# A change to a kernel

A Trainium2 kernel in Tile. Each change is traced through the code before it is run; then its result is given, and at the end why.

## The inputs

From the reference program:

~~~python
D_MODEL = 1024
BATCH = 1
SEQ = 2048
DEPTH = 2
DEC_BATCH = 1
DEC_SEQ = 64
PAST_LEN = 256
CHUNK = 64
HEAD_DIM = 64
N_HEADS_A = 16
N_KV_A = 2
WINDOW_A = 128
PAST_CHUNKS_A = WINDOW_A // CHUNK
N_HEADS_B = 16
PAST_CHUNKS_B = 8
REL_CLIP_B = 128
T5_BUCKETS = 32
T5_MAX_DIST = 128
WIDTH_A = N_HEADS_A * HEAD_DIM
WIDTH_B = N_HEADS_B * HEAD_DIM
IN_A = 2 * WIDTH_A + 2 * N_KV_A * HEAD_DIM
IN_B = 2 * WIDTH_B + 2 * N_HEADS_B * HEAD_DIM
EPS = 1e-6
NEG_INF = -1e30
kernel_name = 'hybrid_streaming_swa_sink_chunkband_step'
_drawn_inputs = setup_inputs
def setup_inputs(seed: int = 0) -> dict:
    key = jax.random.key(seed)
    ks = jax.random.split(key, 20)
    f32 = jnp.float32
    la = min(WINDOW_A, PAST_LEN)
    lb = min(PAST_CHUNKS_B * CHUNK, PAST_LEN)
    nrm = lambda k, shape, s=1.0: (jax.random.normal(k, shape, f32) * s).astype(f32)
    return {
        'x_prompt': nrm(ks[0], (BATCH, SEQ, D_MODEL)),
        'x_sample': nrm(ks[1], (DEC_BATCH, DEC_SEQ, D_MODEL)),
        'cache_k_a': nrm(ks[2], (DEC_BATCH, la, N_KV_A, HEAD_DIM)),
        'cache_v_a': nrm(ks[3], (DEC_BATCH, la, N_KV_A, HEAD_DIM)),
        'cache_k_b': nrm(ks[4], (DEC_BATCH, lb, N_HEADS_B, HEAD_DIM)),
        'cache_v_b': nrm(ks[5], (DEC_BATCH, lb, N_HEADS_B, HEAD_DIM)),
        't5_table': nrm(ks[6], (T5_BUCKETS, N_HEADS_A), 0.3),
        'norm_a': 1.0 + nrm(ks[7], (D_MODEL,), 0.02),
        'w_in_a': nrm(ks[8], (D_MODEL, IN_A), D_MODEL ** -0.5),
        'q_norm_a': 1.0 + nrm(ks[9], (HEAD_DIM,), 0.02),
        'k_norm_a': 1.0 + nrm(ks[10], (HEAD_DIM,), 0.02),
        'sinks_a': nrm(ks[11], (N_HEADS_A,), 0.5),
        'w_out_a': nrm(ks[12], (WIDTH_A, D_MODEL), WIDTH_A ** -0.5),
        'norm_b': 1.0 + nrm(ks[13], (D_MODEL,), 0.02),
        'w_in_b': nrm(ks[14], (D_MODEL, IN_B), D_MODEL ** -0.5),
        'q_norm_b': 1.0 + nrm(ks[15], (HEAD_DIM,), 0.02),
        'k_norm_b': 1.0 + nrm(ks[16], (HEAD_DIM,), 0.02),
        'rel_bias_b': nrm(ks[17], (N_HEADS_B, 2 * REL_CLIP_B + 1), 0.3),
        'w_out_b': nrm(ks[18], (WIDTH_B, D_MODEL), WIDTH_B ** -0.5),
    }
def setup_inputs(seed=0):
    import zlib
    import numpy as np
    out = dict(_drawn_inputs(seed))
    spreads = {}
    factors = {'t5_table': 2.804,
     'norm_a': 2.834,
     'q_norm_a': 8.0,
     'sinks_a': 64.0,
     'norm_b': 2.726,
     'q_norm_b': 8.0,
     'rel_bias_b': 4.377}
    for name, (base, spread) in spreads.items():
        noise = np.random.default_rng([zlib.crc32(name.encode()), seed]).standard_normal(out[name].shape)
        drawn = base * np.exp(spread * noise) if base else spread * noise
        out[name] = __import__('jax').numpy.asarray(drawn.astype(out[name].dtype))
    for name, factor in factors.items():
        out[name] = (out[name] * factor).astype(out[name].dtype)
    return out
~~~

## The kernel

This version passes the check below. Parts that the changes do not touch are left out, as marked.

~~~python
import math
from contextlib import ExitStack
import concourse.bass as bass
import concourse.tile as tile
from concourse import mybir
from concourse.masks import make_identity
from concourse._compat import with_exitstack
F32 = mybir.dt.float32
F32R = mybir.dt.float32r
AF = mybir.ActivationFunctionType
ALU = mybir.AluOpType
AX = mybir.AxisListType
P = 128
D = 1024
KC = 8
SEQ = 2048
TS = 64
TOK = SEQ + TS
UT = 256
NU = SEQ // UT
NT = SEQ // P
NO = 8
OT = TOK // NO
HD = 64
CA = 128
CB = 256
EPS = 1e-6
BIG = 1e30
VL = 383
WB = 3
XB = 3
XR = 5
XN = 7
EARLY = 3
MORE = 4.7
WN = 15
WP = 5
AVG_A = 5.02
AL, AP_ = 0.7, 4
BL, BP_ = 1.8, 4
FR = 0.6
KEEP = [1, 1] + [0] * (NU - 1)
PACE_B = 2.45
PACE_S = 2.9
# ... lines 45 to 50 stand in the diff
    tc: tile.TileContext,
    x0: bass.AP,
    x0_rows: bass.AP,
    w_kv_a: bass.AP,
    w_qg_a: bass.AP,
    w_o_a: bass.AP,
    w_in_b: bass.AP,
    w_o_b: bass.AP,
    norms: bass.AP,
    qk_gain: bass.AP,
    k_gain_row: bass.AP,
    sinks: bass.AP,
    t5_table: bass.AP,
    t5_onehot: bass.AP,
    rel_rev: bass.AP,
    ckt_a: bass.AP,
    cv_a: bass.AP,
    ckt_b: bass.AP,
    cv_b: bass.AP,
# ... lines 70 to 75 stand in the diff
    vb_p: bass.AP,
    ka_s: bass.AP,
    va_s: bass.AP,
    kb_s: bass.AP,
    vb_s: bass.AP,
):
# ... lines 82 to 87 stand in the diff
    def const(shape, name, dt=F32):
# ... lines 89 to 95 stand in the diff
    scores_pool = [None]
    psum_a = psum_b = lambda tag, cols, bufs: psum(tag, cols, bufs, scores_pool[0])
    load = nc.sync.dma_start
    store = nc.sync.dma_start
    ident = const([P, P], "ident")
    make_identity(nc, ident)
    ones = const([P, 2], "ones")
    nc.vector.memset(ones, 1.0)
    mhalf = const([P, 16], "mhalf")
    nc.vector.memset(mhalf, -0.5)
    epst = const([P, 2], "epst")
    nc.vector.memset(epst, EPS)
    gain = const([P, 2, KC], "gain")
    load(gain, norms)
    qkg = const([P, 4], "qkg")
    qsc = const([P, 2], "qsc")
    ksc = const([P, 2], "ksc")
    kgr = const([P, 2, 2 * HD], "kgr")
# ... lines 114 to 116 left out
    held = {}
# ... lines 118 to 136 left out
    def bias_vectors_a():
        oh = held["oh"]
        ps = psum("tp", 512, 1)
        nc.tensor.matmul(ps[:16, :VL], tab[:32, :16], oh[:32, :VL], start=True, stop=True)
        held["va"] = va = t("row", [P, VL], 2)
        nc.vector.tensor_scalar(va[:16, :VL], ps[:16, :VL], -1.0, 1.0, op0=ALU.mult, op1=ALU.mult)
    def bias_vectors_b():
        held["vb"] = vb = t("res", [P, 2 * OT], 2)
        vr = t("res", [P, 2 * OT], 2)
        load(vr[:16, :257], rel_rev)
        nc.vector.memset(vb[:16, 0:127], 0.0)
        nc.vector.tensor_scalar(
            vb[:16, 127:383], vr[:16, 0:256], vr[:16, 0:1], -1.0, op0=ALU.subtract, op1=ALU.mult
        )
    def keep(layer):
        store(vec[layer], held[("va", "vb")[layer]][:16, :VL])
    def spread(layer, q):
        for h in range(4 * q, 4 * q + 4):
            row = t("row", [P, VL], 2)
            ld = load(row, vec[layer, h].partition_broadcast(P))
            st = store(skew[layer, h], row)
# ... lines 158 to 164 stand in the diff
            near = b
        else:
            b = BT[:, 640 * (head % 3) : 640 * (head % 3) + 640]
            near = b[:, 384:640]
            if head < 3:
                nc.gpsimd.memset(b[:, 0:384], 0.0)
        src = skew[layer, head, 0, 127:128]
        load(near, bass.AP(tensor=src.tensor, offset=src.offset, ap=[[VL - 1, P], [1, 256]]))
        nc.gpsimd.memset(near[0:64, 192:256], BIG)
        if layer == 0 or head < 3:
            nc.gpsimd.memset(b[64:128, 0:64], BIG)
        return b
    def spread_first():
        row = t("ph", [P, 6, 256], 2, F32R).bitcast(F32).rearrange("p a b -> p (a b)")[:, : 4 * VL]
        src = vec[0, 0]
        ld = load(
            row.rearrange("p (h v) -> p h v", v=VL),
            bass.AP(tensor=src.tensor, offset=src.offset, ap=[[0, P], [VL, 4], [1, VL]]),
# ... lines 183 to 187 left out
        load(b, bass.AP(tensor=src.tensor, offset=src.offset, ap=[[VL - 1, P], [P * VL, 4], [1, 256]]))
# ... lines 189 to 191 left out
    def copy_caches(i):
        dst, src, n = (
# ... lines 194 to 200 left out
    og = [dr.tile([P, KC, TOK], F32, tag=n, name=n) for n in ("oga", "ogb")]
    x1 = dr.tile([P, KC, TOK], F32, tag="x1", name="x1")
    xs = dr.tile([P, 2 * KC * TOK], F32, tag="xsa", name="xsa")
    xo = dr.tile([P, 4 * NU + 1, 8 * P], F32, tag="xo", name="xo")
    class Item:
        pass
    class Background:
        def __init__(self):
            self.queue, self.anchors, self.cost, self.lazy = [], {}, 0.0, False
        def put(self, cost, fn, urgent=False, lazy=False):
            it = Item()
            it.fn, it.cost, it.urgent = fn, cost, urgent
            if urgent:
                self.queue.insert(sum(q.urgent for q in self.queue), it)
            else:
                self.queue.append(it)
            self.cost += cost
            if not (self.lazy or lazy):
                self.run(it)
            return it
# ... lines 221 to 223 left out
        def run(self, it):
            if it.fn is None:
                return
            fn, it.fn = it.fn, None
            self.queue.remove(it)
            self.cost -= it.cost
            traced = nc.cur_bb.bb.instructions
            start = len(traced)
            fn()
            for x in traced[start:]:
                a = self.anchors.get(x.engine)
                if a is not None and self.lazy:
                    tc.add_manual_dep(
                        x, a.name,
                        mybir.DependencyInfo(mybir.DependencyClass.NoSync, mybir.DependencyReason.DATA),
                        reason="background",
                    )
        def drain(self, budget):
            while self.queue and budget > 0:
                budget -= self.queue[0].cost
                self.run(self.queue[0])
# ... lines 245 to 251 stand in the diff
            for c in range(KC // J):
                chunks.append((src[c // 2, :, J * (c % 2) : J * (c % 2 + 1), :], C, J, J * c))
        spare = 3 if len(specs) > 1 else 0
        def fetch():
            c = len(raws)
            if c < len(chunks):
                src, C, J, _ = chunks[c]
                if spare and c % 2 and c > WB:
                    raw = t("p", [P, 640], 3)[:, :512]
                else:
                    raw = t("wraw", [P, 512], WB)
                rv = raw.rearrange("p (k c) -> p k c", k=J)
                held["w"] = load(rv, src).ins
                raws.append(rv)
        def split(i, w):
# ... lines 267 to 272 stand in the diff
                    nc.scalar.copy(wh, rv)
                    nc.vector.tensor_tensor(wl, rv, wh.bitcast(F32), op=ALU.subtract)
                else:
                    for j in range(J):
                        s = gain[:, g, k0 + j : k0 + j + 1]
                        r = nc.scalar.activation(wh[:, j, :], rv[:, j, :], AF.Identity, scale=s)
                        if C == 256:
                            held["wh"] = r.ins
                        nc.vector.scalar_tensor_tensor(
                            wl[:, j, :], rv[:, j, :], s, wh[:, j, :].bitcast(F32),
                            op0=ALU.mult, op1=ALU.subtract,
                        )
                fetch()
            return fn
        ws, todo = [], []
        for i, (_, C, J, k0) in enumerate(chunks):
            if k0 == 0:
                ws.append([])
            w = Item()
            todo.append((i, w))
            for j in range(J):
                ws[-1].append((w, j))
        def emit(m=len(chunks)):
            while len(raws) < min(WB + spare, len(chunks)):
                fetch()
            for _ in range(min(m, len(todo))):
                i, w = todo.pop(0)
                w.item = bg.put(0.66, split(i, w), lazy=filler.n > 0)
        return ws, fetch, emit
    def weights_of(w, k):
# ... lines 303 to 308 stand in the diff
        v = xx[:, : 4 * T].rearrange("p (e k s) -> p e k s", e=2, k=2)
        return v[:, 0], v[:, 1]
    def load_act(src, o, T, squares=False, joint=False, lead=None, cache=None, cached=False):
        x = Item()
        x.parts, x.items, x.squares, x.sum = [], [], [], []
        raws = []
        def kept(c):
            return cache[:, o * 2 * KC + 4 * c * T : o * 2 * KC + 4 * (c + 1) * T]
        if cached:
            for c in range(4):
                xx = t("xx", [P, 4 * OT], XN, F32R)
                held["last"] = load(xx[:, : 4 * T].bitcast(F32), kept(c)).ins
                x.parts.append(parts_of(xx, T, joint))
            return x
        def fetch():
            c = len(raws)
            if c < 4:
                raw = t("xraw", [P, 2 * OT], XR)
                rv = raw[:, : 2 * T].rearrange("p (k s) -> p k s", k=2)
                held["last"] = load(rv, src[:, 2 * c : 2 * c + 2, o : o + T]).ins
                raws.append(rv)
        def split(c):
            def fn():
                if len(raws) <= c:
                    bg.run(x.squares[c - XB])
                rv = raws[c]
                xx = t("xx", [P, 4 * OT], XN, F32R)
                xh, xl = parts = parts_of(xx, T, joint)
                if joint:
                    nc.scalar.copy(xh[:, :, :T], rv)
                    nc.gpsimd.tensor_tensor(xh[:, :, T:], rv, xh[:, :, :T].bitcast(F32), op=ALU.subtract)
                else:
                    nc.scalar.copy(xh, rv)
                    nc.gpsimd.tensor_tensor(xl, rv, xh.bitcast(F32), op=ALU.subtract)
                x.parts.append(parts)
                if cache is not None:
                    store(kept(c), xx[:, : 4 * T].bitcast(F32))
                if not squares:
                    fetch()
            return fn
        def square(c):
            def fn():
                s2 = t("res", [P, 2 * OT], 2)[:, : 2 * T].rearrange("p (k s) -> p k s", k=2)
                sq = nc.scalar.activation(s2, raws[c], AF.Square)
                if lead is not None and c > 0:
                    behind(sq.ins, held["wh"])
                part = t("ev", [P, 256], 4)[:, : 2 * T if joint else T]
                nc.vector.tensor_tensor(part[:, :T], s2[:, 0], s2[:, 1], op=ALU.add)
                if x.sum:
                    nc.vector.tensor_tensor(x.sum[0][:, :T], x.sum[0][:, :T], part[:, :T], op=ALU.add)
                else:
                    x.sum.append(part)
                if joint and c == 3:
                    nc.vector.tensor_copy(x.sum[0][:, T:], x.sum[0][:, :T])
                fetch()
            return fn
        for _ in range(XB):
# ... lines 366 to 385 left out
    def add_squares(half, m, o, rv):
        s2 = [t("pa", [P, 384], 4)[:, :OT] for _ in range(2)]
        for k in range(2):
            nc.scalar.activation(s2[k], rv[:, k], AF.Square)
        def fn():
            if half or m == 3:
                nc.vector.tensor_tensor(s2[0], s2[0], s2[1], op=ALU.add)
            cut = (o // UT + 1) * UT
            for t0, t1 in ((o, cut), (cut, o + OT)):
                a, b = (s2[k][:, t0 - o : t1 - o] for k in range(2))
                acc = sums_of(t0, t1 - t0)
                if half or m == 3:
                    b = acc
                nc.vector.tensor_tensor(acc, a, b, op=ALU.add)
                if half == 1 and m == 3 and t0 == SEQ:
                    nc.vector.tensor_copy(sums_of(TOK, TS), sums_of(SEQ, TS))
        return fn
    def scales_of(t0, t1):
        ps = psum("o", 512, 1)
# ... lines 405 to 413 left out
    def token_scales(layer, unit, x, ps):
# ... lines 415 to 418 left out
        _, T, tiles = unit
# ... lines 420 to 433 left out
    def row_scales(unit):
        _, T, tiles = unit
        w = len(tiles)
        tt = tiles[0][0]
        acc = t("ms", [P, 4])
        for i, (_, t0, n) in enumerate(tiles):
            r0 = (tt + i) * P
            for h in range(2):
                raw = t("xraw", [P, 2 * OT], XR)
                for d in range(0, P, n):
                    load(raw[d : d + n, 0:512], x0_rows[r0 : r0 + n, 512 * h : 512 * h + 512])
                s2 = t("res", [P, 2 * OT], 2)
# ... lines 446 to 454 left out
    def project_b(e, n, xc, w, res):
        ps = psum("pj", 512, 2)
        for k in range(KC):
            wh, wl = weights_of(w, k)
# ... lines 459 to 466 left out
            else:
                xh, xl = (a[:, k % 4] for a in xc.op["A%d%d" % (e + 1, k // 4 + 1)])
# ... lines 469 to 477 left out
    def operand(xx):
        v = xx[:, : 8 * P].rearrange("p (e k s) -> p e k s", e=2, k=4)
        return v[:, 0], v[:, 1]
    def load_b(unit, hp):
        u, T, tiles = unit
        x = Item()
        x.op, x.items = {}, []
        def cached(n, i):
            xx = t("xx", [P, 4 * OT], XN, F32R)
# ... lines 487 to 492 left out
        if T == TS:
# ... lines 494 to 496 left out
            raw = t("xraw", [P, 2 * OT], XR)[:, :512].rearrange("p (k s) -> p k s", k=8)
            held["last"] = load(raw, x1[:, :, SEQ:TOK]).ins
            def fn():
                xx = t("xx", [P, 4 * OT], XN, F32R)
                x.joint = v = xx[:, : 8 * P].rearrange("p (k s) -> p k s", k=8)
                split(xx, v[:, :, :TS], v[:, :, TS:], raw, 4 * NU)
# ... lines 503 to 505 left out
        raw = {}
# ... lines 507 to 512 left out
        def part(n, src):
            def fn():
                xx = t("xx", [P, 4 * OT], XN, F32R)
                xh, xl = operand(xx)
                split(xx, xh, xl, raw[src], 4 * u + SLOT[n])
                x.op[n] = xh, xl
# ... lines 519 to 526 left out
    def project(tile_, xc, w, C, res, ps=None):
        tt, t0, n = tile_
        ps = ps or psum("pj", 512, 2)
        for k in range(KC):
            wh, wl = weights_of(w, k)
            xh, xl = xc.parts[k // 2]
# ... lines 533 to 539 left out
            else:
                xh, xl = (a[:, k % 2, t0 : t0 + n] for a in (xh, xl))
# ... lines 542 to 549 left out
    def evacuate(layer, tt, n, ps, C, G, b=None):
# ... lines 551 to 561 left out
        for dst, src in pieces:
# ... lines 563 to 569 left out
    def head_norm(n, src, whole=False):
        H = src.shape[1] // HD
        f = []
        def squares_whole():
            sq = t("sq", [P, 256], 2)
# ... lines 575 to 580 left out
        def squares():
            sq = t("sq", [P, 256], 2)
# ... lines 583 to 591 left out
        def scale():
            fv = f[0][:n, :H]
            sv = src.rearrange("p (h d) -> p h d", d=HD)
            nc.vector.tensor_tensor(sv, sv, fv.unsqueeze(2).to_broadcast([n, H, HD]), op=ALU.mult)
        return [bg.put(0.15 * H, squares_whole if whole else squares, True), bg.put(0.1 * H, scale, True)]
    def gate(n, g):
        def fn():
            W = g.shape[1]
            e = t("sq", [P, 256], 2)
            nc.scalar.activation(e[:n, :W], g, AF.Tanh, scale=0.5)
            nc.vector.scalar_tensor_tensor(g, e[:n, :W], 1.0, g, op0=ALU.add, op1=ALU.mult)
        return [bg.put(0.3, fn)]
    def split_v(n, src, vt):
        sv = src.rearrange("p (h d) -> p h d", d=HD)
        nc.scalar.copy(vt[:n, :, 0:HD], sv)
        nc.gpsimd.tensor_tensor(vt[:n, :, HD:P], sv, vt[:n, :, 0:HD].bitcast(F32), op=ALU.subtract)
    def store_kv(layer, n, kn, v, kdst, vdst):
        def fn():
            ko = t("sq", [P, 256], 2)[:, : 2 * HD]
            nc.gpsimd.tensor_tensor(ko[:n], kn, kgr[:n, layer, :], op=ALU.mult)
# ... lines 612 to 622 stand in the diff
            held["VB"] = t("VT", [P, NT, 2 * HD], 1), t("VS", [P, 3, 2 * HD], 1)
        return held["VB"]
    def split_to(dst_hi, dst_lo, src, scale=None):
        if scale is None:
            a = nc.scalar.copy(dst_hi, src)
            b = nc.vector.tensor_tensor(dst_lo, src, dst_hi.bitcast(F32), op=ALU.subtract)
        else:
            a = nc.scalar.activation(dst_hi, src, AF.Identity, scale=scale)
            b = nc.vector.scalar_tensor_tensor(
                dst_lo, src, scale, dst_hi.bitcast(F32), op0=ALU.mult, op1=ALU.subtract
            )
        return a, b
    def load_cache(ktsrc, vsrc, C, both):
        st = t("res", [P, 2 * OT], 2)
        raw, r2, rv = st[:, 0:256], st[:, 128:256], st[:, 256:512]
        load(raw[:, :C], ktsrc)
        if both:
            split_to(KSA[0:64, 0:C], KSA[64:128, 0:C], raw[0:64, :C])
            split_to(KSB[64:128, 0:C], KSB[0:64, 0:C], raw[64:128, :C])
        else:
            load(r2[0:64, :C], ktsrc[64:128, :])
            split_to(KSA[0:64, 0:C], KSA[64:128, 0:C], raw[0:64, :C])
            split_to(KSB[0:64, 0:C], KSB[64:128, 0:C], r2[0:64, :C])
        rvv = rv[:, : C].rearrange("p (c h d) -> p c h d", h=2, d=HD)
        load(rvv, vsrc)
        nt = C // P
        if both:
            nc.scalar.copy(value_tiles()[1][:, :nt], rvv.rearrange("p c h d -> p c (h d)"))
            return
        for c in range(nt):
            split_to(VS[:, c, :, 0:HD], VS[:, c, :, HD:P], rvv[:, c])
    def transpose(out, in_):
# ... lines 655 to 661 stand in the diff
    for q in Q2:
        zero(q[64:128])
    def low_queries():
        turn[0] += 1
        return Q2[turn[0] % 2]
    class Filler:
        def __init__(self):
            self.jobs, self.n, self.gen, self.done, self.total = [], -1, None, 0.0, 0.0
            self.attending = False
        def add(self, prefetch, weights, gen, early=True):
            j = Item()
            j.prefetch, j.weights, j.gen, j.early = prefetch, weights, gen, early
            self.jobs.append(j)
        def step(self):
            if self.gen is None:
# ... lines 677 to 699 left out
            if not self.attending:
                bg.drain(FR * c)
            return True
        def to(self, mark):
            while self.done < mark - 0.01 and self.step():
                pass
    filler = Filler()
    finished = {}
    def layer_a():
        items = []
        st = Item()
        st.w, st.x, st.bias, st.emit = {}, {}, {}, {}
        def add_unit(qd, place, unit):
# ... lines 713 to 719 left out
            def prefetch():
# ... lines 721 to 731 left out
            def weights(*m):
# ... lines 733 to 738 left out
            def take_kv(it, ps):
                tt, t0, n = it.tile
                last = u == NU
# ... lines 742 to 754 left out
            def both(gens):
                left, c = list(gens), [0.0] * len(gens)
# ... lines 757 to 764 left out
            def first():
# ... lines 766 to 783 left out
            def gen():
# ... lines 785 to 823 left out
        def keys(it):
# ... lines 825 to 827 left out
            tp = psum_a("sa", 512, 4)[:, :n]
# ... lines 829 to 841 left out
        def turned(it, done):
            tp = psum("tp", 512, 1)
# ... lines 844 to 870 left out
        def lows(it):
# ... lines 872 to 879 left out
        def scores(it):
# ... lines 881 to 891 left out
            K = (KA, KB)[kv]
            if u == NU:
                K = (KSA, KSB)[kv]
# ... lines 895 to 904 left out
            for h in range(4):
                if h % 2 == 0:
                    S = psum_a("sa", 512, 4)
# ... lines 908 to 952 left out
        def outputs(it):
# ... lines 954 to 956 left out
            O = psum("o", 512, 1)
# ... lines 958 to 995 left out
    def gate_t(GT, n):
        J = GT.shape[1]
        gt = t("gt", [P, 256], 1)
# ... lines 999 to 1001 left out
    def finish_pairs(Ov, gtv, n, dst):
        J = gtv.shape[1]
        o1 = t("o1", [P, 256])
# ... lines 1005 to 1011 left out
    def layer_b():
        its = []
        st = Item()
        st.w, st.x, st.bias, st.emit = {}, {}, {}, {}
        def add_unit(hp, unit):
# ... lines 1017 to 1020 left out
            last = u == NU
            cols = slice(2 * hp * HD, (2 * hp + 2) * HD)
            def prefetch():
# ... lines 1024 to 1027 left out
            def weights(*m):
# ... lines 1029 to 1035 left out
            def take_vg(e, v, g):
                tt, _, n = tiles[e]
# ... lines 1038 to 1041 left out
            def keep_kv(e, v):
                tt, _, n = tiles[e]
# ... lines 1044 to 1049 left out
            def gen():
# ... lines 1051 to 1056 left out
                gt = t("pb", [P, 256], 6).rearrange("p (e d) -> p e d", e=2)
# ... lines 1058 to 1072 left out
        def queries(it):
# ... lines 1074 to 1079 left out
            tp = psum("tp", 512, 1)
# ... lines 1081 to 1095 left out
            def low(hh, rows):
                def fn():
                    nc.vector.scalar_tensor_tensor(
                        q2[rows, hh, :T], qt[hh], qsc[rows, 1:2], q1[rows, hh, :T].bitcast(F32),
                        op0=ALU.mult, op1=ALU.subtract,
                    )
                    nc.vector.scalar_tensor_tensor(
                        kd[hh][halves[1 - hh]], kt[hh], gk[rows], kd[hh][rows].bitcast(F32),
                        op0=ALU.mult, op1=ALU.subtract,
                    )
                    nc.vector.tensor_copy(q1[halves[1 - hh], hh, :T], q1[rows, hh, :T].bitcast(F32))
                return fn
            it.todo = [bg.put(1.0, low(hh, rows), True) for hh, rows in enumerate(halves)]
        def scores(it, i, h):
# ... lines 1110 to 1114 left out
            last = u == NU
# ... lines 1116 to 1130 left out
            S = psum_b("sb", 1024, 2)
            rows = halves[h]
            o = 512 - near
            for c0, c1 in ((0, near), (near, nk)):
                if c0 == c1:
                    continue
                kk = K[:, k0 + c0 : k0 + c1]
                dst = S[:n, o + c0 : o + c1]
# ... lines 1139 to 1167 left out
        def values(it, i, h):
            u, T, tiles = it.unit
            last = u == NU
# ... lines 1171 to 1183 left out
            copy = (nc.scalar.copy, nc.vector.tensor_copy)[i]
# ... lines 1185 to 1193 left out
        def outputs(it):
            u, T, tiles = it.unit
            last = u == NU
            sizes = it.sizes
            O, gt = it.O, it.gt
# ... lines 1199 to 1201 left out
            else:
# ... lines 1203 to 1206 left out
                for kt in range(max(tb - 4, 0), ta + 1):
                    mm.append((vb[:, kt], kt - it.base, 0, UT))
                if ta < 4:
                    mm.append((vb[:, tb], tb - it.base, P, UT))
            for x, (v, c, q0, q1_) in enumerate(mm):
                for h, rows in enumerate(halves):
                    nc.tensor.matmul(
                        O[rows, q0:q1_], v[:, rows], it.pt[h][:, c, q0:q1_],
                        start=x == 0, stop=x == len(mm) - 1,
                        tile_position=(0, rows.start),
                    )
            o1 = t("o1", [P, 256])[:, :T]
            nc.vector.tensor_tensor(o1, O[:, :T], gt[:, 0], op=ALU.mult)
            store(og[1][:, it.hp, u * UT : u * UT + T], o1)
            finished[1, u] = finished.get((1, u), 0) + 1
        def pipeline():
            filler.attending = False
            bg.lazy = True
# ... lines 1225 to 1231 stand in the diff
            prev = pend = None
            for x, it in enumerate(its):
                heads = [(i, h) for h in range(2) for i in range(len(it.unit[2]))]
                c0 = filler.done
                end, near = c0 + (PACE_B if len(heads) == 4 else PACE_S) * len(heads), 1e9
                if x + 2 < len(its):
                    near = its[x + 2].mark
                    if len(its[x + 1].unit[2]) + len(its[x + 2].unit[2]) < 4:
                        near += MORE
                    end = max(its[x + 2].mark, min(end, its[x + 3].mark - 1.0 if x + 3 < len(its) else end))
                def goal(s):
                    filler.to(c0 + min((end - c0) * s / (2 * len(heads)), (near - c0) * s / NS))
                for y, (i, h) in enumerate(heads):
# ... lines 1245 to 1247 left out
                    bg.share(BL, BP_)
                    goal(2 * y + 1)
                    nxt = None
                    if prev is not None:
                        values(*prev)
                        bg.share(BL, BP_)
# ... lines 1254 to 1259 left out
                    goal(2 * y + 2)
                    if y == (QY if len(heads) == 4 else QS) and x + 1 < len(its):
                        queries(its[x + 1])
                        near = 1e9
                assert x + 2 >= len(its) or its[x + 2].ready
            values(*prev)
            filler.to(filler.done + 1.3)
            gates(prev[0])
            filler.to(filler.done + 1.3)
            assert pend is None
# ... lines 1270 to 1289 stand in the diff
                w = st.w
                for m in range(4):
# ... lines 1292 to 1313 stand in the diff
                                held.pop("sq")()
# ... lines 1315 to 1340 stand in the diff
    (512, D),
    (P, 2 * HD),
    (P, 2 * HD),
    (CB, D),
    (CB, D),
]
def _t5_onehot():
    import numpy as np
    rel = np.arange(VL) - 255
    n = np.abs(rel)
# ... lines 1351 to 1353 left out
    oh = np.zeros((32, VL), np.float32)
    oh[b, np.arange(VL)] = 1.0
    return oh
def kernel(**inputs):
# ... lines 1358 to 1413 left out
    ins["ck_a_rows"] = np.stack(
        [a["cache_k_a"][0].reshape(CA, 2 * HD), a["cache_v_a"][0].reshape(CA, 2 * HD)]
    )
    ins["ck_b_rows"] = np.stack(
        [a["cache_k_b"][0].reshape(CB, D), a["cache_v_b"][0].reshape(CB, D)]
    )
    nc = _bacc.Bacc("TRN2", target_bir_lowering=False, num_devices=1, dynamic_dma_scratch_size=1024)
    arrays, args = {}, []
    for name, arr in ins.items():
        arr = np.ascontiguousarray(arr)
        arrays[f"in_{name}_dram"] = arr
        args.append(
            nc.dram_tensor(f"in_{name}_dram", arr.shape, _mybir.dt.from_np(arr.dtype), kind="ExternalInput").ap()
        )
    for i, shape in enumerate(_OUTS):
        args.append(nc.dram_tensor(f"out_{i}_dram", shape, _mybir.dt.float32, kind="ExternalOutput").ap())
    with _tile.TileContext(nc, schedule_with_timeline_sim=True) as tc:
# ... lines 1431 to 1437 stand in the diff
~~~

## The check

Each version is built for the chip and then run in the instruction-level simulator with its race detector on. The run must end, and the outputs must be finite and agree with the reference within bounds. A version can fail by a data race, a semaphore race, a deadlock, NaN or inf, wrong values, a read of memory that it has not written, or a refusal by the build. The simulator fills memory that was never written with NaN and refuses most reads of bytes that still belong to an earlier tile. Tile gives a tile its slot at its first write; tiles of one tag take their slots in the order in which the code first writes them, while other ready work may be reordered; a deadlock over slots is found when the kernel is built.

## Change 1, to the kernel above

~~~diff
--- before.py
+++ after.py
@@ -45,6 +45,11 @@
 QY = 1
 QS = 0
 NS = 4
+DT = 256
+ATTENTION = {
+    "p", "ph", "pl", "q1", "G", "gt", "o1", "pa", "pb", "sq", "f", "nm", "sm", "VT", "VS",
+}
+AHEAD = 2
 @with_exitstack
 def hybrid_encoder_kernel(
     ctx: ExitStack,
@@ -70,6 +75,7 @@
     ck_a_rows: bass.AP,
     ck_b_rows: bass.AP,
     y: bass.AP,
+    y_s: bass.AP,
     ka_p: bass.AP,
     va_p: bass.AP,
     kb_p: bass.AP,
@@ -82,6 +88,8 @@
     nc = tc.nc
     cp = ctx.enter_context(tc.tile_pool(name="cp", bufs=1))
     sb = ctx.enter_context(tc.tile_pool(name="sb", bufs=2))
+    attention = ExitStack()
+    at = attention.enter_context(tc.tile_pool(name="at", bufs=1, reuse_waits="tile"))
     pp = ctx.enter_context(tc.tile_pool(name="pp", bufs=2, space=bass.MemoryType.PSUM))
     dr = ctx.enter_context(tc.tile_pool(name="dr", bufs=1, space=bass.MemoryType.DRAM))
     uid = [0]
@@ -89,7 +97,10 @@
         return cp.tile(shape, dt, tag=name, name=name)
     def t(tag, shape, bufs=2, dt=F32):
         uid[0] += 1
-        return sb.tile(shape, dt, tag=tag, name=f"{tag}_{uid[0]}", bufs=bufs)
+        pool = at if tag in ATTENTION else sb
+        return pool.tile(shape, dt, tag=tag, name=f"{tag}_{uid[0]}", bufs=bufs)
+    def lasting(shape, name, dt=F32):
+        return at.tile(shape, dt, tag=name, name=name, bufs=1)
     def psum(tag, cols, bufs, pool=None):
         uid[0] += 1
         return (pool or pp).tile([P, cols], F32, tag=tag, name=f"{tag}_{uid[0]}", bufs=bufs)
@@ -158,7 +169,7 @@
             if layer or q:
                 behind(ld.ins, held["last"])
                 behind(st.ins, held["last"])
-    BT = const([P, 3 * 640], "BT")
+    BT = lasting([P, 3 * 640], "BT")
     def bias_tile(layer, head):
         if layer == 0:
             b = BT[:, 256 * (head % 7) : 256 * (head % 7) + 256]
@@ -245,7 +256,7 @@
         def share(self, least, parts):
             self.drain(max(least, self.cost / parts))
     bg = Background()
-    def load_weights(g, *specs):
+    def load_weights(g, *specs, small=-1):
         chunks, raws = [], []
         for src, C in specs:
             J = 512 // C
@@ -267,6 +278,12 @@
             def fn():
                 _, C, J, k0 = chunks[i]
                 rv = raws[i]
+                if i == small:
+                    w.h, w.l = ([t("ev", [P, 256], 4, F32R) for _ in range(2)] for _ in range(2))
+                    for e in range(2):
+                        split_to(w.h[e], w.l[e], rv[:, 0, 256 * e : 256 * e + 256])
+                    fetch()
+                    return
                 w.h = wh = t("wh", [P, J, C], WN, F32R)
                 w.l = wl = t("wl", [P, J, C], WN, F32R)
                 if g is None:
@@ -303,6 +320,12 @@
         wt, j = w[k]
         bg.run(wt.item)
         return wt.h[:, j, :], wt.l[:, j, :]
+    def weight_columns(w, k, c0, n):
+        wt, j = w[k]
+        bg.run(wt.item)
+        if isinstance(wt.h, list):
+            return tuple(a[c0 // 256][:, c0 % 256 : c0 % 256 + n] for a in (wt.h, wt.l))
+        return tuple(a[:, j, c0 : c0 + n] for a in (wt.h, wt.l))
     def parts_of(xx, T, joint):
         if joint:
             return xx[:, : 4 * T].rearrange("p (k s) -> p k s", k=2), None
@@ -612,11 +635,11 @@
             store(kdst, ko[:n])
             store(vdst, v)
         return bg.put(0.1, fn)
-    KA = const([P, SEQ], "KA", F32R)
-    KB = const([P, SEQ], "KB", F32R)
+    KA = lasting([P, SEQ], "KA", F32R)
+    KB = lasting([P, SEQ], "KB", F32R)
     VT = t("VT", [P, NT, 2, P], 1, F32R)
-    KSA = const([P, CB + TS], "KSA", F32R)
-    KSB = const([P, CB + TS], "KSB", F32R)
+    KSA = lasting([P, CB + TS], "KSA", F32R)
+    KSB = lasting([P, CB + TS], "KSB", F32R)
     VS = t("VS", [P, 3, 2, P], 1, F32R)
     def value_tiles():
         if "VB" not in held:
@@ -655,7 +678,7 @@
         n = in_.shape[0]
         nc.tensor.transpose(out, in_, ident[:n, :n])
     halves = [slice(0, 64), slice(64, 128)]
-    Q2 = [const([P, 512], f"q2_{i}", F32R) for i in range(2)]
+    Q2 = [lasting([P, 512], f"q2_{i}", F32R) for i in range(2)]
     turn = [0]
     def zero(x):
         nc.gpsimd.memset(x.bitcast(F32), 0.0)
@@ -1225,7 +1248,7 @@
             zero(value_tiles()[1][TS:, 2])
             for q in Q2:
                 zero(q[0:64, 256:512])
-            filler.to(its[1].mark - 3.0)
+            filler.to(its[1].mark - 5.12)
             queries(its[0])
             filler.to(its[1].mark)
             filler.attending = True
@@ -1270,20 +1293,20 @@
             filler.to(filler.done + 2.6)
             outputs(prev[0])
         return pipeline
-    def output_jobs(layer, half, xin, xout):
+    def output_jobs(layer, half, xin, xout, W, count, early=True, small=-1):
         st = Item()
         st.x, st.emit = {}, None
         def weights(*m):
             if st.emit is None:
-                (st.w,), _, st.emit = load_weights(None, ((w_o_a, w_o_b)[layer][half], 512))
+                (st.w,), _, st.emit = load_weights(None, ((w_o_a, w_o_b)[layer][half], 512), small=small)
             st.emit(*m)
         def add_unit(j):
-            o = j * OT
+            o = j * W
             def prefetch():
                 for u, T, tiles in units:
-                    if u * UT < o + OT and u * UT + T > o:
+                    if u * UT < o + W and u * UT + T > o:
                         assert finished[layer, u] == (4 * len(tiles), 8)[layer]
-                st.x[j] = x = load_act(og[layer], o, OT)
+                st.x[j] = x = load_act(og[layer], o, W)
                 return x
             def gen():
                 oc = st.x.pop(j)
@@ -1292,22 +1315,22 @@
                     if m % 2 == 0:
                         c = 4 * half + m
                         res = t("res", [P, 2 * OT], 2)
-                        rv = res.rearrange("p (k s) -> p k s", k=2)
-                        load(rv, xin[:, c : c + 2, o : o + OT])
+                        rv = res[:, : 2 * W].rearrange("p (k s) -> p k s", k=2)
+                        load(rv, xin[:, c : c + 2, o : o + W])
                     ps = psum("pj", 512, 2)
                     for k in range(KC):
                         oh, ol = (a[:, k % 2, :] for a in oc.parts[k // 2])
-                        wh, wl = (a[:, m * P : (m + 1) * P] for a in weights_of(w, k))
-                        nc.tensor.matmul(ps[:, :OT], wh, oh, start=k == 0, stop=False)
-                        nc.tensor.matmul(ps[:, :OT], wh, ol, start=False, stop=False)
-                        nc.tensor.matmul(ps[:, :OT], wl, oh, start=False, stop=k == KC - 1)
+                        wh, wl = weight_columns(w, k, m * P, P)
+                        nc.tensor.matmul(ps[:, :W], wh, oh, start=k == 0, stop=False)
+                        nc.tensor.matmul(ps[:, :W], wh, ol, start=False, stop=False)
+                        nc.tensor.matmul(ps[:, :W], wl, oh, start=False, stop=k == KC - 1)
                         if k < KC - 1:
-                            yield 3 * OT / 2400
-                    nc.vector.tensor_tensor(rv[:, m % 2], ps[:, :OT], rv[:, m % 2], op=ALU.add)
+                            yield 3 * W / 2400
+                    nc.vector.tensor_tensor(rv[:, m % 2], ps[:, :W], rv[:, m % 2], op=ALU.add)
                     if "sq" in held:
                         held.pop("sq")()
                     if m % 2:
-                        store(xout[:, c : c + 2, o : o + OT], rv)
+                        store(xout[:, c : c + 2, o : o + W], rv)
                         if layer == 0:
                             held["sq"] = add_squares(half, m, o, rv)
                             if half == 1 and j == NO - 1 and m == 3:
@@ -1315,26 +1338,237 @@
                     if m == 3:
                         key = ("x1", "y")[layer], j
                         finished[key] = finished.get(key, 0) + 1
-                    yield 3 * OT / 2400
-            filler.total += 96 * OT / 2400
-            filler.add(prefetch, weights if j == 0 else None, gen)
-        for j in range(NO):
+                    yield 3 * W / 2400
+            filler.total += 96 * W / 2400
+            filler.add(prefetch, weights if j == 0 else None, gen, early)
+        for j in range(count):
             add_unit(j)
+        return st
+    def sample_output(st):
+        raw, res = (t("xraw", [P, 2 * OT], XR)[:, :512].rearrange("p (k s) -> p k s", k=KC) for _ in range(2))
+        load(raw, og[1][:, :, SEQ:TOK])
+        load(res, x1[:, :, SEQ:TOK])
+        xx = t("xx", [P, 4 * OT], XN, F32R)
+        x = xx[:, : 8 * P].rearrange("p (k s) -> p k s", k=KC)
+        nc.scalar.copy(x[:, :, :TS], raw)
+        nc.gpsimd.tensor_tensor(x[:, :, TS:], raw, x[:, :, :TS].bitcast(F32), op=ALU.subtract)
+        def work(half):
+            ps = psum("pj", 512, 2)
+            rt = psum("tp", 512, 1)
+            for k in range(KC):
+                wide = 256 if isinstance(st[half].w[k][0].h, list) else 512
+                for c in range(0, 512, wide):
+                    wh, wl = weight_columns(st[half].w, k, c, wide)
+                    out = ps[:, c : c + wide]
+                    if k == 0:
+                        nc.tensor.matmul(out, x[:, k], wh, start=True, stop=False)
+                    nc.tensor.matmul(out[:TS], x[:, k, :TS], wl, start=False, stop=False)
+                    if k > 0:
+                        nc.tensor.matmul(out, x[:, k], wh, start=False, stop=k == KC - 1)
+            for m in range(4):
+                transpose(rt[:TS, m * P : (m + 1) * P], res[:, 4 * half + m])
+            a = t("xraw", [P, 2 * OT], XR)[:, :512]
+            nc.scalar.copy(a, ps)
+            nc.vector.tensor_tensor(a[:TS], ps[:TS], a[TS:], op=ALU.add)
+            nc.vector.tensor_tensor(a[:TS], rt[:TS], a[:TS], op=ALU.add)
+            store(y_s[:, 512 * half : 512 * half + 512], a[:TS])
+        return work
+    def block_output(ow, pw, st):
+        LAST = (SEQ - 2 * DT) // (2 * DT)
+        s = Item()
+        s.A, s.R, s.x, s.T, s.turn = {}, {}, {}, {}, 0
+        def ot(tag, shape, bufs, dt=F32):
+            uid[0] += 1
+            return ow.tile(shape, dt, tag=tag, name=f"{tag}_{uid[0]}", bufs=bufs)
+        def banks():
+            s.turn += 1
+            if s.turn % 4 == 3:
+                return [psum("pj", 512, 2) for _ in range(2)]
+            if s.turn % 4 == 0:
+                return [psum("tp", 512, 1), psum("o", 512, 1)]
+            w = psum("pw", 1024, 2, pw)
+            return [w[:, :512], w[:, 512:]]
+        def weight_raw(k):
+            q = {}
+            for pair in (((1, 1), (0, 1)), ((0, 0), (1, 0))):
+                r = ot("R", [P, 1024], 6)
+                for e, (i, n) in enumerate(pair):
+                    q[i, n] = v = r[:, 512 * e : 512 * e + 512]
+                    kk = 4 * i + k
+                    load(v, w_o_b[n, kk // 2, :, kk % 2, :])
+            s.q = q
+        def weight_sums(k):
+            q = s.q
+            t3, t2, t1, t4 = q[0, 1], q[0, 0], q[1, 1], q[1, 0]
+            op = nc.vector.tensor_tensor
+            op(t3, q[1, 1], t3, op=ALU.subtract)
+            op(t2, t2, t3, op=ALU.add)
+            if k % 2 == 0:
+                s.t4 = ot("p1", [P, 1024], 2)
+            keep4 = s.t4[:, 512 * (k % 2) : 512 * (k % 2) + 512]
+            op(keep4, t4, t2, op=ALU.subtract)
+            op(t1, t1, t2, op=ALU.subtract)
+            for n, v in (("t2", t2), ("t3", t3), ("t1", t1)):
+                w = ot("tw", [P, 2, 512], 12, F32R)
+                split_to(w[:, 0], w[:, 1], v)
+                s.T[n, k] = w[:, 0], w[:, 1]
+            s.last = keep4
+        def weight_last(k, v):
+            def fn():
+                w = t("wh", [P, 1, 512], WN, F32R)[:, 0], t("wl", [P, 1, 512], WN, F32R)[:, 0]
+                split_to(w[0], w[1], v)
+                s.T["t4", k] = w
+            return fn
+        def columns(n, k, m):
+            if n[0] == "t":
+                return tuple(a[:, m * P : m * P + P] for a in s.T[n, k])
+            i, j = int(n[1]), int(n[2])
+            return weight_columns(st[j].w, 4 * i + k, m * P, P)
+        def pair(x):
+            return x.rearrange("p (k s) -> p k s", k=2)
+        def raw(b, i, j):
+            if b >= LAST:
+                return
+            o = 2 * DT * (b + 1) + i * DT
+            out = []
+            for c in range(2):
+                if (i, j) == (0, 1) or (i, j, c) == (1, 1, 1):
+                    r = ot("oq", [P, 512], 3)
+                else:
+                    r = t("xraw", [P, 2 * OT], XR)[:, :512]
+                k = 4 * j + 2 * c
+                load(pair(r), og[1][:, k : k + 2, o : o + DT])
+                out.append(r)
+            s.A[b, i, j] = out
+        def residual(b, i, j):
+            if b >= LAST:
+                return
+            o = 2 * DT * (b + 1) + i * DT
+            s.R[b, i, j] = r = ot("R", [P, 1024], 6)
+            load(r.rearrange("p (k s) -> p k s", k=4), x1[:, 4 * j : 4 * j + 4, o : o + DT])
+        def operand(g):
+            b, n = divmod(g, 7)
+            if b >= LAST:
+                return
+            A = lambda i, j: s.A[b, i, j]
+            op = nc.vector.tensor_tensor
+            if n == 1:
+                s.A[b, "s1"] = [ot("os", [P, 512], 4) for _ in range(2)]
+                s.A[b, "s2"] = [ot("os", [P, 512], 4) for _ in range(2)]
+            out = []
+            for c in range(2):
+                if n == 1:
+                    op(s.A[b, "s1"][c], A(1, 0)[c], A(1, 1)[c], op=ALU.add)
+                    op(s.A[b, "s2"][c], s.A[b, "s1"][c], A(0, 0)[c], op=ALU.subtract)
+                elif n == 3:
+                    op(A(1, 0)[c], A(0, 0)[c], A(1, 0)[c], op=ALU.subtract)
+                elif n == 6:
+                    s2 = s.A[b, "s2"][c]
+                    op(s2, A(0, 1)[c], s2, op=ALU.subtract)
+                key = ((b, 0, 0), (b, "s2"), (b, 0, 1), (b, 1, 0), (b, "s1"), (b, 1, 1), (b, "s2"))[n]
+                a = s.A[key][c]
+                xx = t("xx", [P, 4 * OT], XN, F32R)
+                hi, lo = xx[:, :512], xx[:, 512:1024]
+                nc.scalar.copy(hi, a)
+                e = nc.vector if c else nc.gpsimd
+                e.tensor_tensor(lo, a, hi.bitcast(F32), op=ALU.subtract)
+                out.append((pair(hi), pair(lo)))
+            s.x[g] = out
+        def product(b, n):
+            g = 7 * b + n
+            if n == 2:
+                raw(b + 1, 0, 0)
+            elif n == 3:
+                residual(b + 1, 0, 0)
+                residual(b + 1, 0, 1)
+            elif n == 4:
+                raw(b + 1, 1, 0)
+                raw(b + 1, 1, 1)
+            elif n == 5:
+                raw(b + 1, 0, 1)
+                residual(b + 1, 1, 1)
+                residual(b + 1, 1, 0)
+            operand(g + AHEAD)
+            x = s.x.pop(g)
+            name = "ababcbc"[n]
+            first = n in (0, 1, 4)
+            if first:
+                s.bank[name] = banks()
+            acc = s.bank[name]
+            w = ("w00", "t2", "w10", "t3", "t1", "t4", "w11")[n]
+            R = lambda i, j: s.R[b, i, j]
+            def add(e, i, j, srcs):
+                r = R(i, j)
+                e.tensor_tensor(r[:, 512 * h : 512 * h + 512], srcs, r[:, 512 * h : 512 * h + 512], op=ALU.add)
+            if n == 0:
+                p1 = ot("p1", [P, 1024], 2)
+            for h in range(2):
+                for e in range(2):
+                    m = 2 * h + e
+                    dst = acc[h][:, DT * e : DT * e + DT]
+                    for k in range(4):
+                        xh, xl = (a[:, k % 2] for a in x[k // 2])
+                        wh, wl = columns(w, k, m)
+                        nc.tensor.matmul(dst, wh, xh, start=first and e == 0 and k == 0, stop=False, skip_group_check=True)
+                        nc.tensor.matmul(dst, wh, xl, start=False, stop=False, skip_group_check=True)
+                        nc.tensor.matmul(dst, wl, xh, start=False, stop=k == 3, skip_group_check=True)
+                if n == 0:
+                    c = p1[:, 512 * h : 512 * h + 512]
+                    nc.scalar.copy(c, acc[h])
+                    for i, j in ((0, 1), (1, 1), (1, 0)):
+                        add(nc.gpsimd, i, j, c)
+                else:
+                    i, j = ((0, 1), (0, 0), (1, 1), (1, 1), (1, 0), (0, 1))[n - 1]
+                    add(nc.vector, i, j, acc[h])
+            if n in (2, 4, 5, 6):
+                o = 2 * DT * (b + 1) + i * DT
+                store(y[:, 4 * j : 4 * j + 4, o : o + DT], R(i, j).rearrange("p (k s) -> p k s", k=4))
+        s.bank = {}
+        def run(sample):
+            left = filler.total - filler.done
+            lows = []
+            for k in range(4):
+                weight_raw(k)
+                weight_sums(k)
+                bg.put(0.7, weight_last(k, s.last), lazy=True)
+                filler.to(filler.done + left / 5)
+            raw(0, 0, 0)
+            raw(0, 1, 0)
+            raw(0, 1, 1)
+            work = sample()
+            operand(0)
+            raw(0, 0, 1)
+            for i, j in ((0, 1), (1, 1), (1, 0), (0, 0)):
+                residual(0, i, j)
+            filler.to(filler.total)
+            work(1)
+            operand(1)
+            work(0)
+            bg.drain(1e9)
+            for b in range(LAST):
+                for n in range(7):
+                    product(b, n)
+        return run
     with tc.manual_schedule(engines={mybir.EngineType.PE}):
         attend_a = layer_a()
         for half in range(2):
-            output_jobs(0, half, x0, x1)
+            output_jobs(0, half, x0, x1, OT, NO)
         attend_b = layer_b()
-        for half in range(2):
-            output_jobs(1, half, x1, y)
+        st = {1: output_jobs(1, 1, x1, y, DT, 2)}
+        st[0] = output_jobs(1, 0, x1, y, DT, 2, False, 7)
         with tc.tile_pool(name="pa", bufs=4, space=bass.MemoryType.PSUM) as scores_pool[0]:
             attend_a()
         with tc.tile_pool(name="pb", bufs=2, space=bass.MemoryType.PSUM) as scores_pool[0]:
             attend_b()
         filler.attending = False
-        filler.to(filler.total)
+        attention.close()
+        with tc.tile_pool(name="ow", bufs=1, reuse_waits="tile") as ow, tc.tile_pool(
+            name="pw", bufs=2, space=bass.MemoryType.PSUM, reuse_waits="tile"
+        ) as pw:
+            block_output(ow, pw, st)(lambda: sample_output(st))
 _OUTS = [
-    (P, KC, TOK),
+    (P, KC, SEQ),
+    (TS, D),
     (P, 2 * HD),
     (P, 2 * HD),
     (512, D),
@@ -1431,7 +1665,7 @@
         hybrid_encoder_kernel(tc, *args)
     r = _run(nc, [arrays], core_ids=[0])
     got = [r.results[0][f"out_{i}_dram"] for i in range(len(_OUTS))]
-    yt = got[0].transpose(2, 1, 0).reshape(1, TOK, D)
-    return (yt[:, :SEQ], yt[:, SEQ:]) + tuple(
-        got[i].reshape(1, got[i].shape[0], got[i].shape[1] // HD, HD) for i in range(1, len(_OUTS))
+    yt = got[0].transpose(2, 1, 0).reshape(1, SEQ, D)
+    return (yt, got[1].reshape(1, TS, D)) + tuple(
+        got[i].reshape(1, got[i].shape[0], got[i].shape[1] // HD, HD) for i in range(2, len(_OUTS))
     )
~~~

### Trace

**Step 1, the hunks in order.**
- Constants: adds `DT = 256`, the set `ATTENTION` and `AHEAD = 2`. `XR = 5`, `XN = 7` and `WN = 15` keep their values.
- Arguments: adds `y_s`.
- Pools: a new pool `at`; `t()` sends `ATTENTION` tags there; `lasting` allocates BT, KA, KB, KSA, KSB and Q2 in it.
- `load_weights`: `small` puts one chunk in four "ev" tiles; `weight_columns` reads either form.
- `layer_b` pipeline: an offset goes from 3.0 to 5.12.
- `output_jobs`: width W, a count, `early`, `small`; it returns `st`.
- New `sample_output`: tags xraw, xx, pj, tp.
- New `block_output`: tags R, p1, tw, oq, os, wh, wl, xraw, xx; PSUM pw, pj, tp, o.
- Tail: `attention.close()`, pools ow and pw, and `_OUTS` with y of 2048 columns plus (64, 1024).

**Step 2, coverage of the outputs.** Layer 1 jobs run j = 0, 1 at W = 256, which is tokens 0 to 511. `LAST = (2048 - 512) // 512` = 3. Block b starts at 512(b+1): 512, 1024, 1536, with i adding 256, so the last column is 2047. The 64 sample tokens go to `y_s` in two halves of 512. `_OUTS` lists y, then `y_s`, in argument order, and the host reads `got[1]` as the sample. Everything is covered once.

**Step 3, is the seven-product algebra right?** Weights: t3 = B11 − B01; t2 = B00 + t3; keep4 = B10 − t2; t1 = B11 − t2 = B01 − B00. Activations: s1 = A10 + A11; s2 = s1 − A00; at n = 3, A10 becomes A00 − A10; at n = 6, s2 becomes A01 − s2. Bank a holds P1, then P1 + A01·B10, which goes to (0,0). Bank b goes to (0,1) after n = 1, to (1,1) after n = 3, and to (1,0) after n = 5 with keep4's sign already negative. Bank c goes to (1,1) at n = 4 and to (0,1) at n = 6. P1 is added to the three others through `p1`. These are Winograd's sums, and each `store` follows that block's last addition.

**Step 4, PSUM.** pj 2 + tp 1 + o 1 + pw 2×2 = 8 banks, with pa and pb already closed. `start=first and e == 0 and k == 0` clears a whole bank once. The e = 1 half then finds clear bits and overwrites, as the Trainium skill's PSUM page states for a matmul without the first flag. Later products in a or b find the bits set and add. In `work`, k = 0 starts all 512 columns, and the 256-wide pieces occur only at k = 7. Consistent as to the bits.

**Step 5, operand legality.** `tensor_tensor(a[:TS], ps[:TS], a[TS:])` has one PSUM and one SBUF input, so the rule on two SBUF quadrants does not bite. The gpsimd `add` reads `c`, an SBUF copy, not PSUM. `x` in `sample_output` takes 8·128 = 1024 of 1056 columns. Legal.

**Step 6, wh slots.** Half 1 takes 8, half 0 takes 7 plus "ev": 15 of 15. The four t4 tiles must take slots of half 1's chunks 0 to 3, whose last readers are in `work(1)`. They need to be first written after half 0's seven, and that rests on when the filler emits half 0's weights; those lines are left out. Left open.

**Step 7, xraw slots in `run`.** There are five slots. Do the loads before `sample()` leave room for it?
- `raw(0, 0, 0)`: the condition `(i, j) == (0, 1) or (i, j, c) == (1, 1, 1)` is false for both c: 2 xraw.
- `raw(0, 1, 0)`: false for both: 2 xraw, total 4.
- `raw(0, 1, 1)`: c = 0 xraw, total 5; c = 1 goes to oq.
- `work = sample()`: two more xraw tiles, written by `load(raw, og[1]...)` and `load(res, x1...)`. These are sixth and seventh in this group.

So the sample's raw tile needs the release of one of the five block-0 tiles.

**Step 8, when can one of those five be released?** Every reader must be done.
- A00[c]: `nc.scalar.copy(hi, a)` and the lo subtraction in `operand(0)`, s2 in `operand(1)`, the difference in `operand(3)`.
- A10[c]: s1 in `operand(1)`, then the difference and its split in `operand(3)`.
- A11[0]: s1, then the split in `operand(5)`.

Each of the five therefore has a reader that writes a fresh "xx" tile, in `operand(0)`, `operand(3)` or `operand(5)`.

**Step 9, can those xx tiles be written first?** The code order of xx first writes is: the job tiles, the sample's xx (`nc.scalar.copy(x[:, :, :TS], raw)` inside `sample_output`), then `operand(0)`, which stands after `work = sample()`. Tiles of one tag are first written in code order, so `operand(0)`'s xx cannot precede the sample's xx, however free the seven slots are.

The sample's xx needs sample raw loaded. Sample raw needs an xraw slot. The slot needs A00, A10 or A11[0] released. Each release needs an xx write that comes after the sample's xx. The cycle closes with four members, and no reordering of ready work opens it.

**Step 10, does anything else free an xraw slot?** Earlier xraw tiles from the half 0 jobs are released by their own splits, but those slots are taken by the five loads, which come before the sample's in tag order. No filler step lands between the raws. Lines before 699 in `step` are left out, yet they can add xraw tiles, not slots. `operand(3)`'s in-place difference needs no xx, but A00 still waits for `operand(0)`'s copy. The finding stands for b = 0, since 0 < LAST.

**Step 11, the PE side, briefly.** `work(1)` precedes `product(0, 0)` on the manually ordered PE, and its matmuls need `x`, so PE stops there too. `operand(3)` and `operand(5)` are traced later still, which agrees with the cycle.

**Step 12, the rest.** `attention.close()` comes after the pipeline; `load_weights` reaches for tag "p" only with two specs, which the output jobs do not have. The 5.12 offset depends on unit costs in lines left out; 5.12 equals one 128-token tile's 24 matmuls of 512 columns. The space total cannot be formed.

**Step 13, weighing.** The cycle of steps 7 to 9 follows from printed lines and holds on every schedule. The wh order and the offset are only possible trouble. The forecast is a slot deadlock found while the kernel is built.

Verdict before the run: it deadlocks (chance of passing: 6 in 100).

### Result

The version deadlocked.

~~~text
DeadlockException: Deadlock detected!
Tile xraw_5318_25843 (needed by I-25845, InstDMACopy from kernel.py::1349) is waiting for a slot of tag 'xraw' of pool 'sb' (bufs=5); all of that tag's slots are held by xraw_5312_25831, xraw_5313_25833, xraw_5314_25835, xraw_5315_25837, xraw_5316_25839.
Tile wh_5284_25667 (needed by I-25669, InstTensorCopy from kernel.py::650) is waiting for a slot of tag 'wh' of pool 'sb' (bufs=15); all of that tag's slots are held by wh_5033_24405, wh_5039_24429, wh_5042_24435, wh_5045_24441, wh_5050_24461, wh_5116_24745, wh_5120_24763, wh_5122_24767, wh_5210_25257, wh_5218_25303, wh_5221_25309, wh_5224_25315, wh_5231_25344, wh_5234_25350, wh_5236_25354.
Tile oq_5359_26202 (needed by I-26203, InstDMACopy from kernel.py::1440) is waiting for a slot of tag 'oq' of pool 'ow' (bufs=3); all of that tag's slots are held by oq_5317_25841, oq_5323_25856, oq_5324_25858.
Tile R_5366_26269 (needed by I-26270, InstDMACopy from kernel.py::1448) is waiting for a slot of tag 'R' of pool 'ow' (bufs=6); all of that tag's slots are held by R_5325_25860, R_5326_25862, R_5327_25864, R_5328_25866, R_5352_26136, R_5353_26138.
If the tiles on a line above must be live at the same time, raise bufs= for their tag or give some of them another tag.
  line 1664, in kernel: with _tile.TileContext(nc, schedule_with_timeline_sim=True) as tc:
~~~

## Why change 1 failed

Another version passed the same check. Against the failing version:

~~~diff
--- before.py
+++ after.py
@@ -1355,19 +1355,19 @@
         def work(half):
             ps = psum("pj", 512, 2)
             rt = psum("tp", 512, 1)
-            for k in range(KC):
+            for k in (0, 7, 1, 2, 3, 4, 5, 6):
                 wide = 256 if isinstance(st[half].w[k][0].h, list) else 512
                 for c in range(0, 512, wide):
                     wh, wl = weight_columns(st[half].w, k, c, wide)
                     out = ps[:, c : c + wide]
                     if k == 0:
                         nc.tensor.matmul(out, x[:, k], wh, start=True, stop=False)
-                    nc.tensor.matmul(out[:TS], x[:, k, :TS], wl, start=False, stop=False)
+                    nc.tensor.matmul(out[:TS], x[:, k, :TS], wl, start=False, stop=False, skip_group_check=wide < 512)
                     if k > 0:
-                        nc.tensor.matmul(out, x[:, k], wh, start=False, stop=k == KC - 1)
+                        nc.tensor.matmul(out, x[:, k], wh, start=False, stop=k == 6, skip_group_check=wide < 512)
             for m in range(4):
                 transpose(rt[:TS, m * P : (m + 1) * P], res[:, 4 * half + m])
-            a = t("xraw", [P, 2 * OT], XR)[:, :512]
+            a = t("res", [P, 2 * OT], 2)[:, :512]
             nc.scalar.copy(a, ps)
             nc.vector.tensor_tensor(a[:TS], ps[:TS], a[TS:], op=ALU.add)
             nc.vector.tensor_tensor(a[:TS], rt[:TS], a[:TS], op=ALU.add)
@@ -1526,7 +1526,7 @@
         s.bank = {}
         def run(sample):
             left = filler.total - filler.done
-            lows = []
+            work = sample()
             for k in range(4):
                 weight_raw(k)
                 weight_sums(k)
@@ -1535,15 +1535,14 @@
             raw(0, 0, 0)
             raw(0, 1, 0)
             raw(0, 1, 1)
-            work = sample()
             operand(0)
             raw(0, 0, 1)
             for i, j in ((0, 1), (1, 1), (1, 0), (0, 0)):
                 residual(0, i, j)
             filler.to(filler.total)
             work(1)
+            work(0)
             operand(1)
-            work(0)
             bg.drain(1e9)
             for b in range(LAST):
                 for n in range(7):
~~~

The message's first line shows the root. xraw_5318 waits for one of five "xraw" slots, held by xraw_5312 to xraw_5316. In `run`, `raw(0, 0, 0)` takes two, `raw(0, 1, 0)` two, and `raw(0, 1, 1)` one plus oq_5317. The next tile, 5318, is the sample's `raw`: the message names line 1349, which is `load(raw, og[1][:, :, SEQ:TOK])`, six lines above `def work(half):` at 1355.

Each holder is released only after a split into a fresh "xx" tile: A00 in `operand(0)`, A10 in `operand(3)`, A11[0] in `operand(5)`. Those come in the code after `work = sample()`, whose own "xx" needs the sample's `raw`. The deciding rule is Tile's, as the check states it: tiles of one tag are first written in code order. So sample xx waits for sample raw, which waits for an xraw slot, which waits for a later xx.

The other three lines look like consequences. wh_5284 likely waits for half 1's chunks 0 to 3, last read in `work(1)`, which needs the sample's `x`. The oq and R lines wait for block work behind it.

The cure is `work = sample()` moved ahead of the weight loop and `raw` calls. Its companion turns `a` in `work` from "xraw" to "res": `a` would otherwise queue behind the five block tiles, and its "tp" bank holds up `work(0)`. That likely second cycle was not run. These two edits remove the waits.

On a chip. The build stops while the instructions are being ordered, so no program exists and nothing reaches a chip.

The trace in hindsight. The forecast was right. Steps 7 to 9 decided it: 2 + 2 + 1 = 5 xraw tiles against `XR` = 5, then the xx order. The five holders and the waiting DMA copy in the message agree.

Step 7 counts two sample tiles and so passes over `a` in `work`, a further xraw demand that the repair also moves.

Step 6's doubt is largely settled: fifteen wh tiles numbered 5033 to 5236 hold the tag when 5284 waits, which fits eight of half 1 and seven of half 0. It waits as a consequence. Step 6, step 10 on `step`, and step 12 on 5.12 rested on left-out lines; the result says nothing of the offset.

To carry over. When a change adds loads to a shared tag, count the tiles live at each new load against its slots, and trace each holder's release. If every holder's release needs a tile of a second tag first written after the waiting work's tile of that tag, and that tile's first write itself needs the missing slot, the build deadlocks.
